# A change to a kernel

A Trainium2 kernel in raw Bass. Each change is traced through the code before it is run; then its result is given, and at the end why.

## The inputs

From the reference program:

~~~python
D_MODEL = 1024
BATCH = 1
SEQ = 256
DEPTH = 2
DEC_BATCH = 1
DEC_SEQ = 256
PAST_LEN = 128
N_EVEN = (DEPTH + 1) // 2
N_ODD = DEPTH // 2
EPS = 1e-6
SSD_HEADS = 16
SSD_HEAD_DIM = 64
SSD_INNER = SSD_HEADS * SSD_HEAD_DIM
SSD_GROUPS = 2
SSD_HPG = SSD_HEADS // SSD_GROUPS
SSD_STATE = 128
SSD_CONV = 3
SSD_CHUNK = 128
SSD_CONV_DIM = SSD_INNER + 2 * SSD_GROUPS * SSD_STATE
MLA_HEADS = 8
MLA_Q_LORA = 256
MLA_KV_LORA = 128
MLA_NOPE = 128
MLA_ROPE = 64
MLA_V = 128
MLA_QBLOCK = 128
ROPE_THETA = 10000.0
EVEN_IN = SSD_INNER + SSD_CONV_DIM + 2 * SSD_HEADS + MLA_Q_LORA + MLA_KV_LORA + MLA_ROPE
EVEN_MIX = SSD_INNER + MLA_HEADS * MLA_V
GLA_HEADS = 4
GLA_KEY = D_MODEL // 2
GLA_VAL = D_MODEL
GLA_HK = GLA_KEY // GLA_HEADS
GLA_HV = GLA_VAL // GLA_HEADS
GLA_GATE_RANK = 16
GLA_GATE_NORM = 16.0
GLA_CHUNK = 64
ODD_IN = 2 * GLA_KEY + 2 * GLA_VAL + 2 * GLA_GATE_RANK
D_FF = 2816
FFN_CONV = 3
kernel_name = 'hybrid_ssd_mla_gla_encoder'
~~~

The reference program's inputs, by name, type and shape:

~~~text
x_prompt: float32 [1, 256, 1024]
x_sample: float32 [1, 256, 1024]
hyb_w_in: float32 [1, 1024, 3040]
ssd_conv_w: float32 [1, 3, 1536]
ssd_conv_b: float32 [1, 1536]
ssd_a_log: float32 [1, 2, 16]
ssd_dt_bias: float32 [1, 2, 16]
ssd_d: float32 [1, 16]
ssd_norm_w: float32 [1, 1024]
mla_q_norm_w: float32 [1, 256]
mla_w_qb: float32 [1, 256, 1536]
mla_kv_norm_w: float32 [1, 128]
mla_w_kvb: float32 [1, 128, 2048]
hyb_w_out: float32 [1, 2048, 1024]
gla_w_in: float32 [1, 1024, 3104]
gla_w_gk2: float32 [1, 2, 16, 512]
gla_b_gk: float32 [1, 2, 512]
gla_norm_w: float32 [1, 256]
gla_w_out: float32 [1, 1024, 1024]
ffn_w_in: float32 [2, 1024, 5632]
ffn_conv_w: float32 [2, 3, 5632]
ffn_conv_b: float32 [2, 5632]
ffn_w_out: float32 [2, 2816, 1024]
norm_w: float32 [2, 4, 1024]
~~~

## The kernel

This version passes the check below. Parts that the changes do not touch are left out, as marked.

~~~python
from contextlib import ExitStack
import concourse.bass as bass
import numpy as np
from concourse import mybir
F32, F32R = mybir.dt.float32, mybir.dt.float32r
ACT, ALU, AX = mybir.ActivationFunctionType, mybir.AluOpType, mybir.AxisListType
P = 128
D = 1024
KD = D // P
SEQ, NREQ = 256, 2
T = SEQ * NREQ
NBLK = T // P
# ... lines 13 to 36 left out
    slot, after, loads, split_at = [], [], [], {}
# ... lines 38 to 57 left out
PAIRS = KD // 2
# ... lines 59 to 70 left out
def build_program(nc, x_in, w_stream, w_gk, params, consts, rope, glac, out):
    ctx = ExitStack()
    with ctx:
        sems = {}
        def sem(name):
            if name not in sems:
                sems[name] = ctx.enter_context(nc.semaphore(name))
            return sems[name]
        def sb(name, cols, dtype=F32, stack=ctx, parts=P):
            return stack.enter_context(nc.sbuf_tensor(name, [parts, cols], dtype))
        xres = sb("xres", KD * T)
# ... lines 82 to 89 left out
        rstd = sb("rstd", T)
# ... lines 91 to 103 left out
        small = sb("small", 16)
# ... lines 105 to 107 left out
        with ExitStack() as s:
            m_ffn = sb("m_ffn", KD * T, F32, s)
# ... lines 110 to 203 left out
        bank = [ctx.enter_context(nc.psum_tensor(f"bank{i}", [P, T], F32)) for i in range(8)]
        def ck(t, c, n=1):
            return t[:, bass.ds(c * T, n * T)]
        def ckr(t, c, r, n=1):
            return t[:].rearrange("p (c r s) -> p c r s", r=NREQ, s=SEQ)[:, c:c + n, r]
# ... lines 209 to 214 left out
        def req(ap):
            return ap.rearrange("p (r s) -> p r s", r=NREQ)
        PER_FFN = {"fin_u": 2 * FF, "fin_mid": 2 * FF, "fin_taps": 4 * FF, "fin_gelu": FF, "fin_prod": FF, "fin_hi": FF,
                   "fin_lo": FF}
        PER_OUT = {"out_m": lambda k: EARLY[k] + 2 * len(LATE[k]), "out_sq": lambda k: EARLY[k],
                   "out_acc": lambda k: EARLY[k] - 1, "out_late": lambda k: len(LATE[k]),
                   "out_lsq": lambda k: 2 * len(LATE[k])}
        PER_HALF = {name: NREQ for name in ("out_ss", "out_sd", "out_rs", "out_sp")}
        PER_HALF |= {"res_t": NREQ * PAIRS, "res_x": NREQ * PAIRS}
        PER_NORM = {"res_hi": NREQ * KD, "res_lo": NREQ * KD, "res_sq": NREQ * PAIRS, "res_red": NREQ, "res_ss": 1,
                    "res_sd": 1, "res_rs": 1, "res_sp": 1, "res_rstd": 1}
        def of(name, k):
            if name in PER_OUT:
                return sum(PER_OUT[name](q) for q in range(k))
            if name in PER_NORM:
                return PER_NORM[name] * (k + 1)
            return {**PER_FFN, **PER_HALF}[name] * k
# ... lines 232 to 236 left out
        def load(sp, f):
            name, u, k0, kts = BLOCKS[f]
            if f in (WIDE[0][0], WIDE[0][0] + 1):
                sp.wait_ge(sem("mla_o"), MHEADS)
            elif f in (WIDE[1][0], WIDE[1][0] + 1):
                sp.wait_ge(sem("gla_s"), 2 * GLA_HEADS)
            elif f >= SLOTS:
                sp.wait_ge(mm, AFTER[f] + 1)
            sp.dma_start(raw[SLOT[f]][:, 0:kts * P], w_stream[name][u][:, k0 * P:(k0 + kts) * P]).then_inc(
                raw_in[SLOT[f]], 16)
        def hi(act, f):
            s, n = SLOT[f], BLOCKS[f][3] * P
            act.wait_ge(raw_in[s], LOADS[f] * 16)
            nc.scalar.activation(whi[s][:, 0:n], raw[s][:, 0:n], ACT.Copy).then_inc(w_hi, 1)
# ... lines 251 to 267 left out
        def product(pe, f, out_ap, a_hi, a_lo, kts=None, k0=0, w0=0, start=True, stop=True, by_chunk=None, r=None,
# ... lines 269 to 272 left out
            for k in range(kts):
# ... lines 274 to 277 left out
                else:
                    ah, al = ckr(a_hi, k0 + k, r)[:, 0], ckr(a_lo, k0 + k, r)[:, 0]
# ... lines 280 to 295 left out
        def rstd_of(r):
            return of_request(bank[6 + r], r)
        def spread_tokens(out_ap, by_token, c0, n):
            for b in range(n):
                last = nc.tensor.matmul(out_ap[:, b * P:(b + 1) * P],
                                        by_token[:, c0 + b:c0 + b + 1].to_broadcast([P, P]), ident[:],
                                        start=True, stop=True)
            return last
        def pe_out(pe, k, a_of_block, first_by_chunk=None, first_beside=None, banks_free=None):
            name, per = OUT[k]
            base = BASE[name]
            for c in range(GROUPED.get(k, 0), EARLY[k]):
                if k in GROUPED:
                    pe.wait_ge(sem("out_m"), of("out_m", k) + c - GROUPED[k] + 1)
                elif c >= 2:
                    pe.wait_ge(sem("out_m"), of("out_m", k) + c - 1)
# ... lines 312 to 321 left out
            for r in range(NREQ):
                done = 0
                for c in LATE[k]:
                    if len(LATE[k]) > 1:
                        pe.wait_ge(sem("out_m"), of("out_m", k) + c - 1 + 2 * r)
                    else:
                        pe.wait_ge(sem("out_m"), of("out_m", k) + c - 1 + r)
# ... lines 329 to 347 left out
        def pe_out_spread(pe, k, r):
            pe.wait_ge(sem("out_rs"), of("out_rs", k) + r + 1)
            spread_tokens(rstd_of(r), small, 8 + 2 * r, 2).then_inc(sem("out_sp"), 1)
        def pe_group(pe, k, name, banks):
            base = BASE[name]
            for r in range(NREQ):
                for c in range(KD):
                    pe.wait_ge(sem("res_lo"), of("res_lo", k) + r * KD + c + 1)
                    for j in range(GROUP[k]):
                        if r == 0 and c == 0:
                            pe.wait_ge(w_lo, base + j + 1)
                        first, last = three(base + j, of_request(banks[j], r), ckr(xw_hi, c, r)[:, 0],
                                            ckr(xw_lo, c, r)[:, 0], c, c == 0, c == KD - 1)
# ... lines 361 to 372 left out
        def pe_res_spread(pe, k):
            pe.wait_ge(sem("ident_in"), 16)
            pe.wait_ge(sem("res_rs"), of("res_rs", k) + 1)
            spread_tokens(bank[6], small, 12, NBLK).then_inc(sem("res_sp"), 1)
        def act_out(act, k, m_tile, between=None):
            name, per = OUT[k]
            base = BASE[name]
            for c in range(EARLY[k]):
# ... lines 381 to 388 left out
                nc.scalar.activation(ck(m_tile, c), obank(k, c)[:], ACT.Copy,
                                     scale=prm("norm", m_norm(k) + c)).then_inc(sem("out_m"), 1)
            his(act, base + EARLY[k] * per)
            nc.scalar.activation(small[:, k + 1:k + 2], prm("eps"), ACT.Sqrt)
            def late(r):
                for i, c in enumerate(LATE[k]):
                    if r == 0:
                        act.wait_ge(sem("out_late"), of("out_late", k) + i + 1)
                    else:
                        act.wait_ge(mm, base + (c + 1) * per)
                    nc.scalar.activation(of_request(cbuf[2 + i], r), late_bank(k, c, r),
                                         ACT.Square).then_inc(sem("out_lsq"), 1)
                    nc.scalar.activation(ckr(m_tile, c, r)[:, 0], late_bank(k, c, r), ACT.Copy,
                                         scale=prm("norm", m_norm(k) + c)).then_inc(sem("out_m"), 1)
            def deviation(r):
                act.wait_ge(sem("out_ss"), of("out_ss", k) + r + 1)
                nc.scalar.activation(small[:, 8 + 2 * r:10 + 2 * r], bank[7][:, 2 * r:2 * r + 2], ACT.Sqrt,
                                     bias=prm("eps"), scale=1.0 / D).then_inc(sem("out_sd"), 1)
            late(0)
            deviation(0)
            if k < 3:
                act_res_high(act, k, 0, 0, 2 * TURN[k] - 2)
            late(1)
            if k < 3:
                act_res_high(act, k, 0, 2 * TURN[k] - 2, 2 * TURN[k])
            deviation(1)
            if between:
                between()
            if k < 3:
                act_res_high(act, k, 0, 2 * TURN[k], KD)
        def act_res_high(act, k, r, c0, c1):
            for c in range(c0, c1):
                act.wait_ge(sem("res_x"), of("res_x", k) + r * PAIRS + c // 2 + 1)
                nc.scalar.activation(ckr(xw_hi, c, r)[:, 0], ckr(xres, c, r)[:, 0], ACT.Copy,
                                     scale=prm("norm", x_norm(k) + c)).then_inc(sem("res_hi"), 1)
        def act_res_squares(act, k, r, sqx):
            for i in range(PAIRS):
                nc.scalar.activation(ckr(sqx, 2 * i, r, 2), ckr(xres, 2 * i, r, 2),
                                     ACT.Square).then_inc(sem("res_sq"), 1)
        def act_res_rstd(act, k, at):
            act.wait_ge(sem("res_ss"), of("res_ss", k) + 1)
            nc.scalar.activation(small[:, 12:16], bank[7][:, 4:8], ACT.Sqrt, bias=prm("eps"),
                                 scale=1.0 / D).then_inc(sem("res_sd"), 1)
            his(act, at)
            if k in (0, 2):
                his(act, at + 1)
            act.wait_ge(sem("res_sp"), of("res_sp", k) + 1)
            nc.scalar.activation(rstd[:], bank[6][:], ACT.Copy).then_inc(sem("res_rstd"), 1)
        def act_res(act, k, sqx):
            name, per = OUT[k]
            end = BASE[name] + KD * per
            act_res_squares(act, k, 0, sqx)
            act_res_high(act, k, 1, 0, KD)
            late = range(BASE[name] + EARLY[k] * per + 1, end + 1)
            his(act, late[0])
            act_res_squares(act, k, 1, sqx)
            for at in late[1:]:
                his(act, at)
            act_res_rstd(act, k, end + 1)
        def pool_add_square(pool, k, c):
            pool.wait_ge(sem("out_sq"), of("out_sq", k) + c + 1)
            if c > 1:
                pool.wait_ge(sem("out_acc"), of("out_acc", k) + c - 1)
            nc.gpsimd.tensor_tensor(sqacc[:], sqacc[:], cbuf[c % 2][:], ALU.add).then_inc(sem("out_acc"), 1)
        def pool_out(pool, k):
            name, per = OUT[k]
            base = BASE[name]
            for c in range(EARLY[k]):
                if c >= GROUPED.get(k, 0):
                    for at in range(base + (1 if k in GROUPED and c == GROUPED[k] else c * per), base + (c + 1) * per):
                        los(pool, at)
                if c:
                    pool_add_square(pool, k, c)
            for at in range(base + EARLY[k] * per, base + KD * per + 1):
                los(pool, at)
        def dve_res(dve, k, m_tile):
            def reciprocals(r):
                cols = slice(8 + 2 * r, 10 + 2 * r)
                dve.wait_ge(sem("out_sd"), of("out_sd", k) + r + 1)
                nc.vector.reciprocal(small[:, cols], small[:, cols]).then_inc(sem("out_rs"), 1)
            def scale(r, i):
                if i == 0:
                    dve.wait_ge(sem("out_sp"), of("out_sp", k) + r + 1)
                if i == PAIRS - 1:
                    dve.wait_ge(sem("out_m"), of("out_m", k) + EARLY[k] + len(LATE[k]) * (r + 1))
# ... lines 474 to 485 stand in the diff
                        scale(r, i + 1)
                    add(r, i)
                    if i < PAIRS - 1 and k < 3:
                        scale(r, i + 1)
                    if k < 3:
                        for c in (2 * i, 2 * i + 1):
                            dve_res_low(dve, k, r, c)
                    if r == 0 and i == TURN[k] - 1:
                        reciprocals(1)
        def dve_res_low(dve, k, r, c):
            dve.wait_ge(sem("res_hi"), of("res_hi", k) + r * KD + c + 1)
            nc.vector.scalar_tensor_tensor(out=ckr(xw_lo, c, r)[:, 0], in0=ckr(xres, c, r)[:, 0],
                                           scalar=prm("norm", x_norm(k) + c), in1=ckr(xw_hi, c, r)[:, 0].bitcast(F32),
                                           op0=ALU.mult, op1=ALU.subtract).then_inc(sem("res_lo"), 1)
        def dve_res_rstd(dve, k, sqx):
            for r in range(NREQ):
                dve.wait_ge(sem("res_sq"), of("res_sq", k) + (r + 1) * PAIRS)
                nc.vector.tensor_reduce(of_request(sqacc, r),
                                        sqx[:].rearrange("p (c r s) -> p r s c", c=KD, r=NREQ)[:, r], AX.X,
                                        ALU.add).then_inc(sem("res_red"), 1)
            dve.wait_ge(sem("res_sd"), of("res_sd", k) + 1)
            nc.vector.reciprocal(small[:, 12:16], small[:, 12:16]).then_inc(sem("res_rs"), 1)
            dve.wait_ge(sem("res_rstd"), of("res_rstd", k) + 1)
        def act_start(act):
            hi(act, 0)
            act.wait_ge(sem("par_in"), 16)
            for r in range(NREQ):
                for c in range(KD):
                    if c % 2 == 0:
                        act.wait_ge(sem(f"x_in{r * PAIRS + c // 2}"), 16)
                    nc.scalar.activation(ckr(xw_hi, c, r)[:, 0], ckr(xres, c, r)[:, 0], ACT.Copy,
                                         scale=prm("norm", x_norm(-1) + c)).then_inc(sem("res_hi"), 1)
            hi(act, 1)
            hi(act, 2)
            for r in range(NREQ):
                act_res_squares(act, -1, r, zbuf)
        def pool_start(pool):
            pool.wait_ge(w_lo, 2)
            lo(pool, nc.gpsimd, 2)
        def dve_start(dve):
            lo(dve, nc.vector, 0)
            for r in range(NREQ):
                for c in range(KD):
                    dve_res_low(dve, -1, r, c)
            lo(dve, nc.vector, 1)
        def pe_start(pe, banks):
            pe.wait_ge(sem("ones_set"), 1)
            for r in range(NREQ):
                product(pe, 0, of_request(banks[0], r), xw_hi, xw_lo, r=r, wait=r == 0, last_of_block=r == 1,
                        by_chunk=("res_lo", r * KD))
            for j in (1, 2):
                product(pe, j, banks[j][:], xw_hi, xw_lo)
        def dve_taps(dve, src, dst, w, n, of, center, taps, count):
            dve.wait_ge(sem(center), count + 1)
            nc.vector.scalar_tensor_tensor(out=req(dst[:])[:, :, 1:SEQ], in0=req(src[:])[:, :, 0:SEQ - 1],
                                           scalar=prm(w, of), in1=req(dst[:])[:, :, 1:SEQ], op0=ALU.mult,
                                           op1=ALU.add).then_inc(sem(taps), 1)
            dve.wait_ge(sem(taps), 2 * count + 1)
            nc.vector.scalar_tensor_tensor(out=req(dst[:])[:, :, 0:SEQ - 1], in0=req(src[:])[:, :, 1:SEQ],
                                           scalar=prm(w, of + 2 * n), in1=req(dst[:])[:, :, 0:SEQ - 1], op0=ALU.mult,
                                           op1=ALU.add).then_inc(sem(taps), 1)
        def scaled(dve, out_ap, src):
            return nc.vector.tensor_tensor(out_ap, src[:], rstd[:], ALU.mult)
        def fbank(j):
            return bank[(2 + j) % 6]
        def pe_fin(pe, l):
            base, k = BASE[f"fin{l}"], 2 * l
            g = GROUP[k]
            pe_group(pe, k, f"fin{l}", [fbank(j) for j in range(g)])
            for j in range(g, 2 * FF):
                if j >= 6:
                    pe.wait_ge(sem("fin_u"), of("fin_u", l) + j - 5)
                product(pe, base + j, fbank(j)[:], xw_hi, xw_lo,
                        beside={2: lambda: pe_res_sums(pe, k), 7: lambda: pe_res_spread(pe, k)} if j == g else None)
        def act_fin(act, l):
            base = BASE[f"fin{l}"]
            for t in range(FF):
                for u in range(2):
                    act.wait_ge(sem("fin_u"), of("fin_u", l) + 2 * t + u + 1)
                    if t:
# ... lines 566 to 577 left out
                nc.scalar.activation(ck(g_hi, t), cbuf[3][:], ACT.Copy).then_inc(sem("fin_hi"), 1)
        def dve_fin(dve, l):
# ... lines 580 to 584 left out
            for t in range(FF):
# ... lines 586 to 600 left out
                nc.vector.tensor_tensor(cbuf[3][:], cbuf[2][:], cbuf[1][:], ALU.mult).then_inc(
# ... lines 602 to 642 left out
        def act_hin(act):
# ... lines 644 to 684 left out
            for j in range(2 * Z0, 24):
                gate(j)
                i = j - TURN0
                if 0 <= i < NBLK:
                    act.wait_ge(sem("xs_T"), 2 * i + 1)
                    nc.scalar.activation(xtok[0][:, i * T:(i + 1) * T], bank[4][:],
                                         ACT.Copy).then_inc(sem("xtok_act"), 1)
# ... lines 692 to 746 left out
        group_rstd = [rstd, sqacc]
# ... lines 748 to 750 left out
        def act_dt(act):
# ... lines 752 to 756 left out
            nc.scalar.activation(small[0:64, 0:1], prm("alog")[0:64], ACT.Exp).then_inc(sem("dt_act"), 1)
# ... lines 758 to 768 left out
        def sp_reach(sp, c):
            if c == 0:
                sp.wait_ge(sem("dt_act"), 9)
                sp.dma_start(gt_rows, gt[:]).then_inc(sem("gt_out"), 16)
                sp.wait_ge(sem("gt_out"), 16)
            if c >= 2:
                sp.wait_ge(sem("ssd_far"), c - 1)
            for u in range(2):
                for d in range(2):
                    row, at = 32 * d + 2 * c + u, P * (1 - d)
                    to = req(reach[c % 2][u * HDIM:(u + 1) * HDIM, :])[:, :, at:at + P]
                    sp.dma_start(to, req(gt_rows[row:row + 1, :])[:, :, at:at + P].broadcast_to([HDIM, NREQ, P])).then_inc(
# ... lines 781 to 787 left out
        def dve_dt_first(dve):
            dve.wait_ge(sem("hin_u"), 1)
            nc.vector.tensor_scalar(dt_f, mq[0:64, 0:T], prm("dtb")[0:64], DT_LEAST, ALU.add, ALU.max).then_inc(
                sem("dt_dve"), 1)
        def dve_dt(dve, meanwhile):
# ... lines 793 to 798 left out
            step(nc.vector.tensor_tensor(dt_f, dt_f, cbuf[3][0:64, :], ALU.add))
            done(2)
            step(nc.vector.tensor_scalar(dta_f, dt_f, small[0:64, 0:1], -1.0, ALU.mult, ALU.mult))
            done(3)
            for r in range(NREQ):
                f = slice(r * SEQ, (r + 1) * SEQ)
                step(nc.vector.tensor_tensor_scan(out=sum_f[0:32, f], data0=ones[0:32, 0:SEQ], data1=dta_f[0:32, f],
                                                  initial=0.0, op0=ALU.mult, op1=ALU.add))
                step(nc.vector.tensor_tensor_scan(out=sum_f[32:64, f][:, ::-1], data0=ones[32:64, 0:SEQ],
                                                  data1=dta_f[32:64, f][:, ::-1],
                                                  initial=0.0, op0=ALU.mult, op1=ALU.add))
            meanwhile(0)
            done(7)
            for d in range(2):
                rows, at = slice(32 * d, 32 * d + 32), P - 1 + d
                total = req(sum_f[rows, :])
                step(nc.vector.tensor_tensor(req(a_f[rows, :]), total,
                                             total[:, :, at:at + 1].broadcast_to([32, NREQ, SEQ]), ALU.subtract))
# ... lines 817 to 826 left out
        def act_picks(act):
            act.wait_ge(sem("ident_in"), 16)
            act.wait_ge(sem("cst_in"), 16)
            for h in (slice(0, 64), slice(64, 128)):
                nc.scalar.activation(ident_r[h, :], ident[h, h], ACT.Copy).then_inc(sem("picks"), 1)
            nc.scalar.activation(eye_r[:], ident[:], ACT.Copy).then_inc(sem("picks"), 1)
            nc.scalar.activation(never_r[:], con("never", 2 * P), ACT.Copy).then_inc(sem("picks"), 1)
# ... lines 834 to 863 left out
        def dve_x_turn(dve, i):
# ... lines 865 to 870 left out
            nc.vector.tensor_tensor(by_head(wx[0], i), by_head(bank[4], 0), far_weight(i, 0), ALU.mult).then_inc(
# ... lines 872 to 876 left out
        def far_weight(i, half):
            at = i * P + 32 * (i % 2) + GHEADS * half
            return cols[:, at:at + GHEADS].unsqueeze(2).broadcast_to([P, GHEADS, HDIM])
        def pool_mask(pool, n):
# ... lines 881 to 883 left out
            nc.gpsimd.tensor_tensor(e.rearrange("p r (s x) -> p r s x", s=2), e.rearrange("p r (s x) -> p r s x", s=2),
                                    own[:, :, 0::3], ALU.mult).then_inc(sem("ssd_m"), 1)
        def pool_far(pool, i):
# ... lines 887 to 889 left out
            nc.gpsimd.tensor_tensor(by_head(wx[1], i), by_head(xtok[1], i), far_weight(i, 1), ALU.mult).then_inc(
# ... lines 891 to 893 left out
        def pool_ssd(pool):
            def add_square(c):
                pool.wait_ge(sem("ssd_sq"), c + 1)
                if c % 4:
# ... lines 898 to 900 left out
                    nc.gpsimd.tensor_tensor(acc[:], acc[:], sqbuf[c % 2][:], ALU.add).then_inc(sem("ssd_acc"), 1)
# ... lines 902 to 912 left out
        def dve_both_ways(dve, n):
            dve.wait_ge(sem("ssd_exp"), EXPS * (n + 1))
            nc.vector.tensor_tensor(ebuf[n % 4][:], ebuf[n % 4][:], abank(n, 1)[:], ALU.add).then_inc(
                sem("ssd_both"), 1)
        def dve_ssd(dve):
            def far_part(c):
                dve.wait_ge(sem("far_mm"), c + 1)
                dve.wait_ge(sem(f"reach_in{c % 2}"), 64 * (c // 2 + 1))
                nc.vector.tensor_tensor(bank[6][:], bank[6][:], reach[c % 2][:], ALU.mult).then_inc(sem("ssd_far"), 1)
            def skip(c):
                dve.wait_ge(sem("ssd_far"), c + 1)
                nc.vector.scalar_tensor_tensor(out=ck(xbc, c), in0=ck(xbc, c), scalar=prm("dskip", c),
                                               in1=bank[6][:], op0=ALU.mult, op1=ALU.add).then_inc(
                                                   sem("ssd_skip"), 1)
            def near_part(c):
                dve.wait_ge(sem("y_mm"), 2 * c + 2)
                dve.wait_ge(sem("ssd_skip"), c + 1)
                nc.vector.tensor_tensor(ck(xbc, c), ck(xbc, c), bank[4 + c % 2][:], ALU.add).then_inc(sem("ssd_y"), 1)
            def gated(c):
                dve.wait_ge(sem("ssd_y"), 2 * c + 1)
                nc.vector.tensor_tensor(ck(zbuf, c), ck(zbuf, c), ck(xbc, c), ALU.mult).then_inc(sem("ssd_y"), 1)
# ... lines 934 to 992 left out
        def dve_ssd_norm(dve, c):
            dve.wait_ge(sem("ssd_rs"), NBLK * (c // 4 + 1))
            nc.vector.tensor_tensor(ck(zbuf, c), ck(zbuf, c), group_rstd[c // 4][:], ALU.mult).then_inc(
                sem("ssd_n"), 1)
        def act_ssd_high(act, c):
            act.wait_ge(sem("ssd_n"), c + 1)
            nc.scalar.activation(ck(xw_hi, c), ck(zbuf, c), ACT.Copy, scale=prm("ssdn", c)).then_inc(
                sem("ssd_hi"), 1)
        def dve_ssd_low(dve, c):
            dve.wait_ge(sem("ssd_hi"), c + 1)
            nc.vector.scalar_tensor_tensor(out=ck(xw_lo, c), in0=ck(zbuf, c), scalar=prm("ssdn", c),
                                           in1=ck(xw_hi, c).bitcast(F32), op0=ALU.mult,
                                           op1=ALU.subtract).then_inc(sem("ssd_lo"), 1)
        def pe_spread(pe, n, first=False):
# ... lines 1007 to 1013 left out
            for d in range(2):
                pick = ident_r[:, 32 * d + n:32 * d + n + 1].to_broadcast([P, P])
                nc.tensor.matmul(abank(v, d)[:].rearrange("p (b x) -> p b x", b=NBLK), never_r[:, d * P:(d + 1) * P],
                                 eye_r[:].unsqueeze(1).broadcast_to([P, NBLK, P]), start=True, stop=False)
# ... lines 1018 to 1079 left out
        def dve_mla_scale(dve):
            for i in range(3):
                dve.wait_ge(sem("mla_rs"), min(i, 1) + 1)
                nc.vector.tensor_tensor(ck(mq, 1 + i), ck(mq, 1 + i), cbuf[2 + min(i, 1)][:],
                                        ALU.mult).then_inc(sem("mla_n"), 1)
        def act_mla_prep(act):
            act.wait_ge(sem("mla_n"), 3)
            act.wait_ge(sem("ssd_y"), 8)
            for i in range(2):
                nc.scalar.activation(ck(qn_hi, i), ck(mq, 2 + i), ACT.Copy, scale=prm("qn", i)).then_inc(
                    sem("mla_hi"), 1)
            act.wait_ge(sem("ssd_y"), 12)
            nc.scalar.activation(ckv_hi[:], ck(mq, 1), ACT.Copy, scale=prm("kvn")).then_inc(sem("mla_hi"), 1)
        def dve_mla_low(dve):
            for i, (dst, src, w) in enumerate(((ck(qn_lo, 0), ck(qn_hi, 0), prm("qn", 0)),
# ... lines 1095 to 1097 left out
                nc.vector.scalar_tensor_tensor(out=dst, in0=ck(mq, 1 + (i + 1) % 3), scalar=w, in1=src.bitcast(F32),
                                               op0=ALU.mult, op1=ALU.subtract).then_inc(sem("mla_lo"), 1)
# ... lines 1100 to 1103 left out
        def dve_mla_rotated(dve):
            dve.wait_ge(sem("rope_in"), 16)
            dve.wait_ge(sem("mla_kr"), 1)
            for i in range(2):
                nc.vector.tensor_tensor(kr_part[i][:], bank[2 + i][:], cosin[:, i * T:(i + 1) * T],
                                        ALU.mult).then_inc(sem("mla_kd"), 1)
        def dve_mla_prep(dve):
            dve.wait_ge(sem("mla_kd"), 2)
            dve.wait_ge(sem("ssd_y"), 16)
            for u in range(2):
                on = slice(64 * u, 64 * u + 64)
                nc.vector.tensor_tensor(kre[u][on, :], kr_part[0][on, :], kr_part[1][on, :],
                                        ALU.add).then_inc(sem("mla_kd"), 1)
# ... lines 1117 to 1256 left out
        def act_mla(act):
            base = BASE["mla"]
            def copy(i, e):
# ... lines 1260 to 1269 left out
                nc.scalar.activation(out_ap, bank[(0, 1, 0, v_bank(i, 1), 1, 0)[e]][:], ACT.Copy).then_inc(
# ... lines 1271 to 1281 left out
            def turned(n):
# ... lines 1283 to 1285 left out
                nc.scalar.activation(probT[:, 0:T], bank[4][:], ACT.Copy).then_inc(sem("mla_pT_act"), 1)
            def outs(n):
                act.wait_ge(sem("mla_o"), n + 1)
                nc.scalar.activation(ck(co_hi, n), bank[6 + n % 2][:], ACT.Copy).then_inc(sem("mla_ohi"), 1)
# ... lines 1290 to 1323 left out
        def dve_mla(dve):
# ... lines 1325 to 1327 left out
            def rope_cos(i):
# ... lines 1329 to 1331 left out
                nc.vector.tensor_tensor(qr[:], ubuf[0][:], cosin[:, 0:T], ALU.mult).then_inc(sem("mla_qr"), 1)
            def rotated(i):
                dve.wait_ge(sem("mla_g"), mla_part(i, "rot"))
                nc.vector.tensor_tensor(ubuf[1][:], bank[4 if i else 3][:], cosin[:, T:2 * T], ALU.mult).then_inc(sem("mla_qr"), 1)
                dve.wait_ge(sem("mla_qr"), 3 * i + 2)
                nc.vector.tensor_tensor(qr[:], qr[:], ubuf[1][:], ALU.add).then_inc(sem("mla_qr"), 1)
            def top(n):
                u = n % 2
                for r in range(NREQ):
                    dve.wait_ge(sem("mla_s"), 2 * n + r + 1)
                    nc.vector.tensor_reduce(stat[:, 16 * u + 2 * r:16 * u + 2 * r + 2], req(bank[2 + r][:]), AX.X,
                                            ALU.max).then_inc(sem("mla_mx"), 1)
                dve.wait_ge(sem("mla_mx"), 2 * n + 2)
                nc.vector.tensor_scalar(stat[:, 16 * u + 4:16 * u + 8], stat[:, 16 * u:16 * u + 4], -QSCALE, None,
                                        ALU.mult).then_inc(sem("mla_nm"), 1)
            def norm(n):
# ... lines 1348 to 1353 left out
                nc.vector.tensor_tensor(pr, pr, stat[:, 16 * u + 12:16 * u + 16].unsqueeze(2).broadcast_to(
                    [P, 4, SEQ]), ALU.mult).then_inc(sem("mla_p"), 1)
# ... lines 1356 to 1440 left out
        def act_gla_loads(act):
            act.wait_ge(sem("out_m"), of("out_m", 2))
# ... lines 1443 to 1445 left out
        def act_gin(act):
# ... lines 1447 to 1466 left out
            for t in range(G0, 12):
                for u in range(2):
# ... lines 1469 to 1472 left out
                    if u == 0:
                        act.wait_ge(sem("v_T"), 2 * (t - G0) + 1)
                        nc.scalar.activation(vtok[:, (t - G0) * D:(t - G0) * D + T], bank[2][:], ACT.Copy).then_inc(
# ... lines 1476 to 1479 left out
        def dve_carries(dve):
# ... lines 1481 to 1495 left out
            def add(d, to, a, c, x, n=1):
                ins = nc.vector.tensor_tensor(pairs[:, d, :, to:to + n], pairs[:, d, :, a:a + n],
                                              chunks[:, d, :, c, x:x + 1].broadcast_to([P, GLA_HEADS * NREQ, n]),
                                              ALU.add)
                ins.then_inc(sem("carry_set"), 1 if n == 1 else 2)
            add(0, 1, 0, 1, CH - 1)
            add(1, 2, 0, 2, 0)
            dve.wait_ge(sem("carry_set"), 14)
            add(0, 3, 1, 2, CH - 1, 2)
            add(1, 4, 1, 1, 0, 2)
        def dve_gin(dve):
            base = BASE["gin"]
            def part(d):
                def body(t, ft):
                    for u in range(2):
                        dve.wait_ge(mm, base + 2 * t + u + 2)
                        scaled(dve, ck(gqkv, 2 * t + u), gbank(1 + 2 * t + u)).then_inc(sem("gin_u"), 1)
                        if u == (t < 3):
# ... lines 1514 to 1516 left out
                            nc.vector.tensor_scalar(ubuf[0][:], bank[4][:], prm("bgk", t), 0.0, ALU.add,
# ... lines 1518 to 1523 left out
                    nc.vector.tensor_tensor_scan(out=way(d, gl[:, bass.ds(t * T, T)]),
                                                 data0=way(d, gmask[:, d:d + T]), data1=way(d, ubuf[0][:]),
                                                 initial=0.0, op0=ALU.mult, op1=ALU.add).then_inc(
# ... lines 1527 to 1598 left out
        def dve_keys(dve, n):
# ... lines 1600 to 1614 left out
            for to, c in ((own, slice(first, first + 3)),
                          (kks(n)[:, :, other * step:other * step + CH].unsqueeze(2), slice(other, other + 1))):
                nc.vector.tensor_tensor(to, k[:, :, c], e[:, :, c], ALU.mult).then_inc(sem("gla_kk"), 1)
            dve.wait_ge(sem("gla_kk"), 5 * n + 2)
            carries = carries_of(hd, d)
            for c in range(NCH):
                if cross(d, c):
# ... lines 1622 to 1624 left out
                    by = carries[:, :, j:j + m].unsqueeze(3).broadcast_to([P, NREQ, m, CH])
                    nc.vector.tensor_tensor(to, own[:, :, s0 - first:s0 - first + m], by,
                                            ALU.mult).then_inc(sem("gla_kk"), 1)
        def carries_of(hd, d):
            return carry[:].rearrange("p (m r j) -> p m r j", r=NREQ, j=8)[:, d * GLA_HEADS + hd]
        def pool_queries(pool, n):
# ... lines 1631 to 1635 left out
            nc.gpsimd.tensor_tensor(qt[n % 4][:], ck(gqkv, hd), qt[n % 4][:], ALU.mult).then_inc(sem("gla_q"), 1)
# ... lines 1637 to 1640 left out
            nc.gpsimd.tensor_tensor(qx[n % 4][:].rearrange("p (r c x) -> p r c x", r=NREQ, x=CH),
                                    qt[n % 4][:].rearrange("p (r c x) -> p r c x", r=NREQ, x=CH)[:, :, c0:c0 + 2],
                                    carries_of(hd, d)[:, :, 6:8].unsqueeze(3).broadcast_to([P, NREQ, 2, CH]),
                                    ALU.mult).then_inc(sem("gla_q"), 1)
# ... lines 1645 to 1648 left out
        def pe_gla(pe):
# ... lines 1650 to 1694 left out
            def spread(hd):
# ... lines 1696 to 1698 left out
                spread_tokens(rstd_bank(hd), gsum, hd * NBLK, NBLK).then_inc(sem("gla_spread"), 1)
# ... lines 1700 to 1733 left out
        def act_gla(act):
            def cross_scores(hd, d):
# ... lines 1736 to 1738 left out
                for r in range(NREQ):
                    at = (2 * r + d) * SEQ + (1 - d) * P
                    nc.scalar.activation(att[hd % 2][:, at:at + P],
                                         sbank(d, r)[:, d * SEQ + (1 - d) * P:d * SEQ + (2 - d) * P],
                                         ACT.Copy, scale=QG).then_inc(sem("gla_att_b" if d else "gla_att_f"), 1)
            def outs(hd):
                for w in range(2):
                    act.wait_ge(sem("gla_o"), 2 * hd + w + 1)
                    nc.scalar.activation(ck(gqkv, 8 + 2 * hd + w), bank[5 + w][:], ACT.Copy).then_inc(
# ... lines 1748 to 1757 left out
            def high(hd):
                for c in (2 * hd, 2 * hd + 1):
                    act.wait_ge(sem("gla_fin"), 2 * c + 2)
                    nc.scalar.activation(ck(xw_hi, c), ck(gg, c), ACT.Copy).then_inc(sem("gla_hi"), 1)
            nc.scalar.activation(small[:, 5:6], prm("eps"), ACT.Exp)
# ... lines 1763 to 1790 left out
        def dve_gla(dve):
            dve.wait_ge(mm, BASE["gin"] + 25)
            def gated(hd):
                dve.wait_ge(sem("gla_spread"), hd + 1)
                for w in range(2):
# ... lines 1796 to 1798 left out
                    nc.vector.scalar_tensor_tensor(out=ubuf[w][:], in0=ck(gqkv, 8 + c), scalar=prm("glan", w),
                                                   in1=rstd_bank(hd)[:], op0=ALU.mult, op1=ALU.mult).then_inc(
                                                       sem("gla_fin"), 1)
                    dve.wait_ge(sem("gla_fin"), 2 * c + 1)
                    nc.vector.tensor_tensor(ck(gg, c), ck(gg, c), ubuf[w][:], ALU.mult).then_inc(sem("gla_fin"), 1)
            def blocks(ap):
                return ap.rearrange("p (b x) -> p b x", x=P)[:, 0::3]
            def own_scores(hd, d):
# ... lines 1807 to 1809 left out
                mask = tri[:, d * P:(d + 1) * P].unsqueeze(1).broadcast_to([P, 2, P])
                scores = [blocks(att[hd % 2][:, r * T:(r + 1) * T]) for r in range(NREQ)]
                other = [blocks(sbank(d, r)[:]) for r in range(NREQ)]
                for r in range(NREQ):
                    nc.vector.tensor_tensor((other if d else scores)[r], blocks(sbank(d, r)[:]), mask,
                                            ALU.mult).then_inc(sem("gla_db" if d else "gla_df"), 1)
                if d:
                    dve.wait_ge(sem("gla_db"), 2 * hd + 2)
                    dve.wait_ge(sem("gla_df"), 2 * hd + 2)
                    for r in range(NREQ):
                        nc.vector.tensor_tensor(scores[r], scores[r], other[r], ALU.add).then_inc(sem("gla_dg"), 1)
            def reciprocals(hd):
                at = slice(hd * NBLK, (hd + 1) * NBLK)
                dve.wait_ge(sem("gla_sd"), hd + 1)
                nc.vector.reciprocal(gsum[:, at], gsum[:, at]).then_inc(sem("gla_rs"), 1)
            def low(hd):
                if hd == 1:
                    dve.wait_ge(sem("gla_lo"), 2)
                dve.wait_ge(sem("gla_o"), 2 * hd + 2)
                for c in (2 * hd, 2 * hd + 1):
                    dve.wait_ge(sem("gla_hi"), c + 1)
                    nc.vector.tensor_tensor(ck(xw_lo, c), ck(gg, c), ck(xw_hi, c).bitcast(F32),
                                            ALU.subtract).then_inc(sem("gla_lo"), 1)
            own_scores(0, 0)
            own_scores(0, 1)
            dve_zero_keys(dve, 3)
            dve_keys(dve, 3)
            own_scores(1, 0)
            dve_keys(dve, 4)
            dve_keys(dve, 5)
            own_scores(1, 1)
            own_scores(2, 0)
            dve_keys(dve, 6)
            dve_keys(dve, 7)
            own_scores(2, 1)
            reciprocals(0)
            own_scores(3, 0)
            own_scores(3, 1)
            gated(0)
            reciprocals(1)
            gated(1)
            reciprocals(2)
            low(1)
            gated(2)
            reciprocals(3)
            low(2)
            gated(3)
            low(3)
        def pool_gla(pool):
            def squares(hd):
                pool.wait_ge(sem("gla_osq"), 2 * hd + 2)
                s0, s1 = gsq[2 * (hd % 2)], gsq[2 * (hd % 2) + 1]
                nc.gpsimd.tensor_tensor(s0[:], s0[:], s1[:], ALU.add).then_inc(sem("gla_sq"), 1)
            for n in (4, 5):
                pool_queries(pool, n)
            squares(0)
            for n in (6, 7):
                pool_queries(pool, n)
            squares(1)
            squares(2)
            pool.wait_ge(sem("gla_s"), 8)
            for c in range(2):
                pool.wait_ge(sem("gla_hi"), c + 1)
                nc.gpsimd.tensor_tensor(ck(xw_lo, c), ck(gg, c), ck(xw_hi, c).bitcast(F32),
                                        ALU.subtract).then_inc(sem("gla_lo"), 1)
            lo(pool, nc.gpsimd, BASE["gout"] + 3)
            squares(3)
            for f in (4, 5):
                lo(pool, nc.gpsimd, BASE["gout"] + f)
        block = ctx.enter_context(nc.Block())
        @block.sync
        def _(sp):
            load(sp, 0)
            for r in range(NREQ):
                for i in range(PAIRS):
                    at = (r * KD + 2 * i) * SEQ
                    sp.dma_start(ckr(xres, 2 * i, r, 2), x_in[:, at:at + 2 * SEQ].rearrange(
                        "p (c s) -> p c s", s=SEQ)).then_inc(sem(f"x_in{r * PAIRS + i}"), 16)
            load(sp, 1)
            load(sp, 2)
            sp.dma_start(ident[:], consts[:, 0:P]).then_inc(sem("ident_in"), 16)
            for f in range(3, TOTAL):
                if f == BASE["hin"] + 16:
                    sp_reach(sp, 0)
                    sp_reach(sp, 1)
                if f == REACH_AT:
                    for c in range(2, KD):
                        sp_reach(sp, c)
# ... lines 1898 to 1904 stand in the diff
        def _(act):
            act.dma_start(par[:], params).then_inc(sem("par_in"), 16)
            act_start(act)
            act.dma_start(cst[:], consts[:, P:NCONST]).then_inc(sem("cst_in"), 16)
            act.dma_start(cosin[:], rope).then_inc(sem("rope_in"), 16)
            act_hin(act)
            act_ssd(act)
            act_mla(act)
            act_out(act, 0, m_hyb)
            act_res(act, 0, m_hyb)
            act_fin(act, 0)
            act_out(act, 1, m_ffn, between=lambda: act_gla_loads(act))
            act_res(act, 1, sqx_ffn)
            act_gin(act)
            act_gla(act)
            act_out(act, 2, m_gla)
# ... lines 1921 to 1926 stand in the diff
            pool_hin(pool)
            pool_ssd(pool)
            pool_mla(pool)
            pool_out(pool, 0)
            pool_fin(pool, 0)
            pool_out(pool, 1)
            pool_gin(pool)
            pool_gla(pool)
# ... lines 1935 to 1940 stand in the diff
            dve.wait_ge(sem("ones_set"), 1)
            dve_start(dve)
            dve.wait_ge(sem("ident_in"), 16)
            dve_res_rstd(dve, -1, zbuf)
            dve_hin(dve)
            dve_ssd(dve)
            dve_mla(dve)
            dve_res(dve, 0, m_hyb)
            dve_res_rstd(dve, 0, m_hyb)
            dve_fin(dve, 0)
            dve_res(dve, 1, m_ffn)
            dve_res_rstd(dve, 1, sqx_ffn)
            dve_gin(dve)
            dve_gla(dve)
            dve_res(dve, 2, m_gla)
            dve_res_rstd(dve, 2, m_gla)
            dve_fin(dve, 1)
            dve_res(dve, 3, m_ffn)
        @block.tensor
        def _(pe):
            pe_hin(pe)
            pe_ssd(pe)
            last_values = pe_mla(pe)
            pe_out(pe, 0, lambda b: (co_hi, co_lo, 0, None) if b else (xw_hi, xw_lo, 0, None),
                   first_by_chunk=(("ssd_lo", 0), ("mla_olo", 0)), first_beside=last_values)
            pe_fin(pe, 0)
            pe_out(pe, 1, ffn_operand(0), banks_free=("fin_u", of("fin_u", 0) + 2 * FF - 3))
            pe_gin(pe)
            pe_gla(pe)
            pe_out(pe, 2, lambda b: (xw_hi, xw_lo, 0, None))
            pe_fin(pe, 1)
# ... lines 1972 to 1977 stand in the diff
def _by_chunk(v):
    return v.reshape(-1, P).T
def _layout(i):
    a = np.arange
    f32 = np.float32
    sample = {}
    x = np.concatenate([i["x_prompt"][0], i["x_sample"][0]], 0)
    sample["x"] = x.T.reshape(KD, P, NREQ, SEQ).transpose(1, 2, 0, 3).reshape(P, KD * T)
    dt0, q0, kv0 = 2560, 2592, 2848
    kr0 = kv0 + P
    misc = np.concatenate([dt0 + a(16), kr0 + a(16), dt0 + 16 + a(16), kr0 + a(16), kr0 + a(ROPE)])
    cols = np.concatenate([misc, kv0 + a(P), q0 + a(QLORA), 1024 + a(1536), a(1024)])
    sample["hin"] = _tiles(i["hyb_w_in"][0], cols)
    qb, kvb = i["mla_w_qb"][0], i["mla_w_kvb"][0]
    queries, keys = [], []
    for h in range(0, MHEADS, 2):
        q_at, kv_at = h * (NOPE + ROPE), h * 2 * P
        nope = [q_at + a(P), q_at + NOPE + ROPE + a(P)]
        rope = np.concatenate([q_at + NOPE + a(ROPE), q_at + 2 * NOPE + ROPE + a(ROPE)])
        queries.append(np.concatenate([_tiles(qb, c)[0] for c in (*nope, rope)], 1))
        keys.append(np.concatenate([kvb[:, kv_at + o:kv_at + o + P].reshape(P, 1, P) for o in (0, 2 * P, P, 3 * P)], 1))
    sample["mla"] = np.concatenate([np.stack(queries), np.stack(keys)], 2)
    sample["hout"] = _tiles(i["hyb_w_out"][0], a(D)).reshape(KD, P, 2, KD, P).transpose(0, 2, 1, 3, 4)
    for l in range(2):
        inner = np.stack([a(FF * P).reshape(FF, P), FF * P + a(FF * P).reshape(FF, P)], 1).reshape(-1)
        sample[f"fin{l}"] = _tiles(i["ffn_w_in"][l], inner)
        sample[f"fout{l}"] = _tiles(i["ffn_w_out"][l], a(D))
    lr0 = 3072
    lr = np.tile(lr0 + a(32), 4)
    sample["gin"] = _tiles(i["gla_w_in"][0], np.concatenate([lr, a(2048), 2048 + a(1024)]))
    sample["gout"] = _tiles(i["gla_w_out"][0], a(D))
    for n, c, k in STREAM:
        sample[n] = np.ascontiguousarray(sample[n]).reshape(c // len(k), P, sum(k) * P)
    wgk = np.zeros((P, 2, 4 * P), f32)
    for d in range(2):
        for part in range(3):
            wgk[32 * part + 16 * d:32 * part + 16 * d + 16, d] = i["gla_w_gk2"][0, d]
    sample["wgk"] = wgk.reshape(P, -1)
    par = np.zeros((P, NPARAM), f32)
    def put(name, v, rows=slice(None)):
        par[rows, PCOLS[name]:PCOLS[name] + v.shape[1]] = v
    put("norm", _by_chunk(i["norm_w"]))
    put("cw", _by_chunk(i["ssd_conv_w"][0]))
    put("cb", _by_chunk(i["ssd_conv_b"][0]))
    for d in range(2):
        rows = slice(32 * d, 32 * d + 16)
        put("dtb", i["ssd_dt_bias"][0].reshape(2, 16, 1)[d], rows)
        put("alog", i["ssd_a_log"][0].reshape(2, 16, 1)[d], rows)
    put("dskip", _by_chunk(np.repeat(i["ssd_d"][0], HDIM)))
    put("ssdn", _by_chunk(i["ssd_norm_w"][0]))
    put("qn", _by_chunk(i["mla_q_norm_w"][0]))
    put("kvn", _by_chunk(i["mla_kv_norm_w"][0]))
    put("bgk", _by_chunk(i["gla_b_gk"][0]))
    put("glan", _by_chunk(i["gla_norm_w"][0]))
    for l in range(2):
        put(f"fw{l}", _by_chunk(i["ffn_conv_w"][l]))
        put(f"fb{l}", _by_chunk(i["ffn_conv_b"][l]))
    put("eps", np.full((P, 1), EPS, f32))
    sample["par"] = par
    return sample
def _constants():
    f32 = np.float32
    n = np.arange(P)
    eye = np.eye(P, dtype=f32)
    up = (n[None, :] >= n[:, None]).astype(f32)
    never = f32(NEVER) * np.concatenate([1 - up.T, 1 - up], 1)
    half = n % ROPE
    rot = np.zeros((P, P), f32)
    src = np.where(half < ROPE // 2, n + ROPE // 2, n - ROPE // 2)
    rot[src, n] = np.where(half < ROPE // 2, -1, 1)
    dup = np.zeros((P, P), f32)
    dup[64 + half, n] = 1
    selrot = np.zeros((P, P), f32)
    selrot[64 + src % ROPE, n] = np.where(half < ROPE // 2, -1, 1)
    cst = np.concatenate([eye, never, rot, dup, selrot], 1)
    inv = (f32(1.0) / (f32(10000.0) ** (np.arange(0, ROPE, 2, dtype=f32) / f32(ROPE)))).astype(f32)
    ang = np.arange(SEQ, dtype=f32)[:, None] * inv[None, :]
    table = [np.tile(np.tile(t(ang).T.astype(f32), (4, 1)), (1, NREQ)) for t in (np.cos, np.sin)]
    gmask = np.tile((np.arange(T + CH) % CH != 0).astype(f32), (P, 1))
    return cst, np.concatenate(table, 1), np.concatenate([gmask, f32(QG) * up, f32(QG) * up.T], 1)
# ... lines 2058 to 2074 left out
~~~

## The check

Each version is built for the chip and then run in the instruction-level simulator with its race detector on. The run must end, and the outputs must be finite and agree with the reference within bounds. A version can fail by a data race, a semaphore race, a deadlock, NaN or inf, wrong values, a read of memory that it has not written, or a refusal by the build. The simulator fills memory that was never written with NaN and refuses most reads of bytes that still belong to an earlier tile.

## Change 1, to the kernel above

~~~diff
--- before.py
+++ after.py
@@ -474,12 +474,25 @@
                 m = ckr(m_tile, 2 * i, r, 2)
                 nc.vector.tensor_tensor(m, m, rstd_of(r).unsqueeze(1).broadcast_to([P, 2, SEQ]),
                                         ALU.mult).then_inc(sem("res_t"), 1)
+            def last(i):
+                m, at = ckr(m_tile, 2 * i, 1, 2), req(bank[i][:])
+                if i == 0:
+                    dve.wait_ge(sem("out_sp"), of("out_sp", k) + 2)
+                nc.vector.tensor_tensor(at, m, rstd_of(1).unsqueeze(1).broadcast_to([P, 2, SEQ]),
+                                        ALU.mult).then_inc(sem("res_t"), 1)
+                dve.wait_ge(sem("res_t"), of("res_t", k) + PAIRS + i + 1)
+                x = ckr(xres, 2 * i, 1, 2)
+                nc.vector.tensor_tensor(x, x, at, ALU.add).then_inc(sem("res_x"), 1)
             def add(r, i):
                 dve.wait_ge(sem("res_t"), of("res_t", k) + r * PAIRS + i + 1)
                 x = ckr(xres, 2 * i, r, 2)
                 nc.vector.tensor_tensor(x, x, ckr(m_tile, 2 * i, r, 2), ALU.add).then_inc(sem("res_x"), 1)
             reciprocals(0)
             for r in range(NREQ):
+                if k == 3 and r == 1:
+                    for i in range(PAIRS - 1):
+                        last(i)
+                    break
                 scale(r, 0)
                 for i in range(PAIRS):
                     if i < PAIRS - 1 and k == 3:
@@ -1898,7 +1911,10 @@
                 load(sp, f)
             for r in range(NREQ):
                 for i in range(PAIRS):
-                    sp.wait_ge(sem("res_x"), of("res_x", 3) + r * PAIRS + i + 1)
+                    if r == NREQ - 1 and i == PAIRS - 1:
+                        sp.wait_ge(sem("last_x"), 1)
+                    else:
+                        sp.wait_ge(sem("res_x"), of("res_x", 3) + r * PAIRS + i + 1)
                     sp.dma_start(ckr(out, 2 * i, r, 2), ckr(xres, 2 * i, r, 2)).then_inc(sem("out_stored"), 16)
             sp.wait_ge(sem("out_stored"), NREQ * PAIRS * 16)
         @block.scalar
@@ -1921,6 +1937,8 @@
             act_res(act, 2, m_gla)
             act_fin(act, 1)
             act_out(act, 3, m_ffn)
+            act.wait_ge(sem("last_sp"), 1)
+            nc.scalar.activation(rstd[:, 0:SEQ], bank[5][:, 0:SEQ], ACT.Copy).then_inc(sem("last_rstd"), 1)
         @block.gpsimd
         def _(pool):
             pool_start(pool)
@@ -1935,6 +1953,13 @@
             pool_out(pool, 2)
             pool_fin(pool, 1)
             pool_out(pool, 3)
+            m, x = (ckr(t, KD - 2, 1, 2) for t in (m_ffn, xres))
+            pool.wait_ge(sem("out_m"), of("out_m", 4))
+            pool.wait_ge(sem("last_rstd"), 1)
+            nc.gpsimd.tensor_tensor(m, m, rstd[:, 0:SEQ].unsqueeze(1).broadcast_to([P, 2, SEQ]), ALU.mult).then_inc(
+                sem("last_t"), 1)
+            pool.wait_ge(sem("last_t"), 1)
+            nc.gpsimd.tensor_tensor(x, x, m, ALU.add).then_inc(sem("last_x"), 1)
         @block.vector
         def _(dve):
             nc.vector.memset(ones[:], 1.0).then_inc(sem("ones_set"), 1)
@@ -1972,6 +1997,7 @@
             pe_out(pe, 3, ffn_operand(1), banks_free=("fin_u", of("fin_u", 1) + 2 * FF - 3))
             pe_out_sums(pe, 3, 1)
             pe_out_spread(pe, 3, 1)
+            spread_tokens(bank[5], small, 10, 2).then_inc(sem("last_sp"), 1)
 def _tiles(w, cols):
     kt = w.shape[0] // P
     return w[:, cols].reshape(kt, P, -1, P).transpose(2, 1, 0, 3)
~~~

### Trace

**1. Hunks, in order.**
- `dve_res`: adds `last(i)`. It multiplies `m_tile` chunks 2i and 2i+1, request 1, by `rstd_of(1)` (bank 7) into `bank[i]`, then adds that bank into `xres`. It uses `out_sp`, `res_t` and `res_x`. For `k == 3, r == 1` it runs for i = 0, 1, 2, then `break`.
- SP: the final store, r = 1 and i = 3, waits `last_x >= 1` instead of `res_x`.
- ACT tail: waits `last_sp`, copies `bank[5][:, 0:256]` to `rstd[:, 0:256]`, increments `last_rstd`.
- Pool tail: waits `out_m` and `last_rstd`, multiplies `m_ffn` chunks 6 and 7 of request 1 by `rstd`, waits `last_t`, adds into `xres`, increments `last_x`.
- PE tail: a second spread of `small[:, 10:12]` into `bank[5]`, incrementing `last_sp`.

**2. DVE counts for k = 3.** `of("res_t", 3)` and `of("res_x", 3)` are both 8·3 = 24. Request 0 is unchanged: four scales and four adds bring each to 28. `last(0)` brings `res_t` to 29 and waits 24+4+0+1 = 29; `last(1)` waits 30; `last(2)` waits 31. `res_x` ends at 31. SP waits 29, 30 and 31 for pairs 0 to 2 of request 1, and never asks for 32. No later phase uses these semaphores. Counts agree.

**3. What `break` removes.** It drops `scale(1, 3)`, `add(1, 3)` and the wait `out_m >= of("out_m", k) + EARLY[k] + len(LATE[k]) * (r + 1)` for request 1. `reciprocals(1)` sits under `r == 0 and i == TURN[k] - 1`, so it still runs. `dve_res_low` is only for k < 3. The dropped `out_m` wait protected pair 3, whose work moves to Pool; Pool waits `of("out_m", 4)`, the sum over all four phases and thus every increment of `act_out(act, 3, m_ffn)`.

**4. Are the m chunks 0 to 5 written when `last` reads them?** DVE waits `out_sp >= 6 + 2 = 8`. PE increments that after `out_rs`, and before it, at late chunk 7, request 0, PE waits `out_m >= of + 6`, which covers chunks 0 to 5. This holds for either printed form of the late wait, and the old code applied its extra wait to pair 3 only.

**5. Operand legality.** `req(bank[i][:])` is [128, 2, 256], the same as `m` and the broadcast `rstd`. The first operation has one PSUM input (bank 7) and a PSUM fp32 output; the second reads one PSUM input. The Trainium skill's PSUM page permits one PSUM tensor input for a VectorE instruction and four-byte writes. The add after the multiply has its `res_t` wait, so the same-engine read-after-write is guarded. Pool touches only `m_ffn`, `xres` and `rstd`, all SBUF. PE writes 256 columns of bank 5 in two 128-column matmuls.

**6. Are banks 0, 1 and 2 free when DVE writes them?** In `pe_fin`, `fbank(j)` is `bank[(2 + j) % 6]`; the last j = 41, 42, 43 land in banks 1, 2, 3. Their reader is the DVE `scaled` work; `act_fin` waits for its `fin_u` increments, and DVE waits for ACT's later `out_sd` before `last` runs. The bodies of `obank` and `late_bank` are left out. The two-deep wait `c - 1` shows that output chunks rotate over two banks, and these may be among 0 and 1. If so, could ACT's last `late(1)` copies still be reading while `last(0)` writes?

The chain is: `late(1)` copies, then `deviation(1)` on ACT, which increments `out_sd`; DVE `reciprocals(1)` waits that and increments `out_rs`; PE waits that and increments `out_sp`; DVE waits `out_sp >= 8`. The copies lie before `deviation(1)` in ACT program order. The skill's PSUM page calls the ScalarE queue strict FIFO and says an engine-attached increment fires on completion. FIFO by itself speaks of the queue, not of completion. However, the counted waits on `out_m`, `res_sq` and `res_hi` throughout the kernel mean "the first n are done" only if ACT completes in order. On that footing the banks are free. The direct `out_m` wait is gone from DVE, so this link is the thinnest one and cannot be fully closed from the printed lines.

**7. Bank 5.** Before PE's new spread, its last fin user is j = 39, read by DVE; `banks_free` requires `fin_u >= of + 41`, which covers it. If bank 5 were also an output bank, ACT's reads precede `deviation(1)`, and `pe_out_spread(pe, 3, 1)` has just waited `out_rs >= 8` on the same engine: the same chain as step 6. ACT then waits `last_sp` before reading; PE writes nothing to bank 5 afterwards.

**8. Bank collision among the new accesses.** PE writes bank 5 while DVE reads bank 7 and uses banks 0 to 2. ACT reads bank 5 while DVE remains on those four. PE's write of bank 7 precedes `out_sp`. No bank is shared at once.

**9. The value spread into bank 5.** `small[:, 10:12]` is `8 + 2r` for r = 1, so these are request 1's reciprocals, ready by the `out_rs` wait already passed. Two blocks of 128 tokens fill columns 0 to 255, exactly the span ACT copies. The values match what bank 7 holds for request 1.

**10. Old users of `rstd`.** The last readers are the DVE `scaled` operations of `dve_fin(dve, 1)`, each of which increments `fin_u`, and `act_fin` waits for them before ACT reaches this copy. The write is ordered.

**11. Pool.** `m_ffn` request 1, chunks 6 and 7, now has no other reader: DVE stops at i = 2. `xres` chunks 6 and 7 were read in phase 2 by ACT and by `dve_res_low`; PE waited `res_lo` and ACT waited `res_x`, and `last_rstd` comes after both. Both Pool operations stay within a partition, and `last_t` separates multiply from add. `m_ffn` remains the name used by `act_out(act, 3, m_ffn)`.

**12. Deadlock.** ACT waits PE, Pool waits ACT, SP waits Pool; nothing in DVE or PE waits on a `last_*` semaphore. All four new semaphores have a single incrementer and a wait value of 1, so no mixed increments occur. Every wait is met.

**13. Weighing.** Arithmetic, counts, operand rules and store waits close. The riskiest new access is DVE's write of `bank[0]` and `bank[1]`, with only `out_sp` between it and ACT's late copies; `dve.wait_ge(sem("out_sp"), of("out_sp", k) + 2)` closes it through `deviation(1)`, given in-order completion on ACT. A race there is the main alternative. The forecast is a pass.

Verdict before the run: it passes the check (chance of passing: 75 in 100).

### Result

The version passed the check.

## Why change 1 passed

A near version failed with a data race:

~~~text
PsumBankConflict: PSUM bank conflict (core 0): Activation READ(bank7) and the earlier DVE READ(bank7) both use PSUM bank 7, partitions 0-31, and nothing orders them: the earlier instruction is DVE instruction #894 and engine Activation is only synchronized with DVE instructions through #893.
Prior Instruction I-5079 : DVE TensorTensor wait:S[out_sp]>=8 out=[dt.float32@bank0_set:[[512, 128], [1, 512]]] in=[dt.float32@m_ffn_set+256:[[4096, 128], [512, 2], [1, 256]], dt.float32@bank7_set+256:[[512, 128], [0, 2], [1, 256]]] op=AluOpType.mult  update:S[res_t]++1
[cut]
~~~

From that version to this one:

~~~diff
--- before.py
+++ after.py
@@ -1938,6 +1938,6 @@
             act_fin(act, 1)
             act_out(act, 3, m_ffn)
-            act.wait_ge(sem("out_sp"), of("out_sp", 3) + 2)
-            nc.scalar.activation(rstd[:, 0:SEQ], rstd_of(1), ACT.Copy).then_inc(sem("last_rstd"), 1)
+            act.wait_ge(sem("last_sp"), 1)
+            nc.scalar.activation(rstd[:, 0:SEQ], bank[5][:, 0:SEQ], ACT.Copy).then_inc(sem("last_rstd"), 1)
         @block.gpsimd
         def _(pool):
@@ -1998,4 +1998,5 @@
             pe_out_sums(pe, 3, 1)
             pe_out_spread(pe, 3, 1)
+            spread_tokens(bank[5], small, 10, 2).then_inc(sem("last_sp"), 1)
 def _tiles(w, cols):
     kt = w.shape[0] // P
~~~

The weak spot is the extra consumer of request 1's `rstd`. `last(i)` keeps DVE reading `rstd_of(1)`, which is bank 7, for three multiplies. ACT needs the same values for Pool at that time.

In the near version ACT waited `out_sp` and copied `rstd_of(1)`. DVE's multiply waits the same `out_sp` value, `wait:S[out_sp]>=8`, so nothing orders the two reads. The message names the pair: an Activation READ(bank7) against the DVE multiply with input `bank7_set+256` and output `bank0_set`, which is `last(0)`. ACT was synchronized with DVE only through #893, likely the reciprocals behind `out_sp`; the multiply is #894.

This version has PE spread the same columns a second time, `spread_tokens(bank[5], small, 10, 2).then_inc(sem("last_sp"), 1)`, and ACT reads `bank[5][:, 0:SEQ]` after `last_sp`. DVE meanwhile uses banks 0, 1, 2 and 7. No bank is shared, so no order between ACT and DVE is needed.

The deciding rule stands in both the message and the Trainium skill's PSUM page: two engines on one bank and quadrant must be ordered, even read against read. That page measures such reads on trn2 as errors with wrong data. No run on a chip is shown for either version.

The trace in hindsight. The forecast was right. Step 8 decided it: "ACT reads bank 5 while DVE remains on those four". Step 9 recounts: columns 10 and 11 are request 1's, and two blocks fill 256 columns.

The waits 29, 30 and 31, the `out_sp` value 8, and banks 1, 2, 3 for j = 41 to 43 all recount.

Step 6 rested on the left-out bodies of `obank` and `late_bank`, and on ACT completing in order; step 7 on the left-out use of `banks_free`. The pass settles these for the simulator only. Step 13 ranked the writes to banks 0 and 1 as riskiest; the near run's reported conflict was on bank 7.

To carry over. When a second engine is given a PSUM value that another engine is still reading, check whether the two reads are ordered or lie in different banks. A shared wait on the producer's semaphore does not order the readers with each other.
